# Final gate projection: extra weight buffers for the last column group, with the low-part and split loops and the closing per-token order reworked around them

A Trainium2 kernel in raw Bass, reviewed for correctness before it was run.

## The reference

~~~python
import math
import jax, jax.numpy as jnp
from jax import lax
import numpy as np
D_MODEL = 2048
BATCH = 1
SEQ = 512
DEPTH = 1
CHUNK = 64
Q_BLOCK = 128
N_HEADS = 16
Q_LORA = 512
KV_LORA = 512
QK_NOPE = 128
QK_ROPE = 64
V_HEAD = 128
MLA_WIDTH = N_HEADS * V_HEAD
ROPE_THETA = 10000.0
LRU_WIDTH = D_MODEL
LRU_BLOCKS = 16
LRU_BLOCK_DIM = LRU_WIDTH // LRU_BLOCKS
CONV_K = 4
LRU_C = 8.0
PLE_DIM = 256
EPS = 1e-6
IN_SIZES = (Q_LORA, KV_LORA, QK_ROPE, MLA_WIDTH, LRU_WIDTH, LRU_WIDTH, D_MODEL, D_MODEL)
IN_TOTAL = sum(IN_SIZES)
IN_SPLITS = tuple(int(s) for s in np.cumsum(IN_SIZES)[:-1])
kernel_name = "hybrid_mla_rglru_gated_merge"
def rms_norm(x, g):
    xf = x.astype(jnp.float32)
    y = xf * lax.rsqrt(jnp.mean(xf * xf, axis=-1, keepdims=True) + EPS)
    return (y * g.astype(jnp.float32)).astype(x.dtype)
def rope_tables(positions):
    inv_freq = ROPE_THETA ** (-jnp.arange(0, QK_ROPE, 2, dtype=jnp.float32) / QK_ROPE)
    ang = positions.astype(jnp.float32)[..., None] * inv_freq
    return jnp.cos(ang), jnp.sin(ang)
def apply_rope(x, cos, sin):
    x1, x2 = jnp.split(x, 2, axis=-1)
    c = cos.astype(x.dtype)
    s = sin.astype(x.dtype)
    return jnp.concatenate([x1 * c - x2 * s, x2 * c + x1 * s], axis=-1)
def mla_branch(q_lat, kv_lat, k_rope_raw, gate, cos, sin, q_a_norm, w_q_b, kv_a_norm, w_kv_b, w_o):
    B, S, _ = q_lat.shape
    q = (rms_norm(q_lat, q_a_norm) @ w_q_b).reshape(B, S, N_HEADS, QK_NOPE + QK_ROPE)
    q_nope, q_rope = q[..., :QK_NOPE], q[..., QK_NOPE:]
    q_rope = apply_rope(q_rope, cos[:, :, None, :], sin[:, :, None, :])
    kv = (rms_norm(kv_lat, kv_a_norm) @ w_kv_b).reshape(B, S, N_HEADS, QK_NOPE + V_HEAD)
    k_nope, v = kv[..., :QK_NOPE], kv[..., QK_NOPE:]
    k_rope = apply_rope(k_rope_raw, cos, sin)
    scale = 1.0 / math.sqrt(QK_NOPE + QK_ROPE)
    n_blk = S // Q_BLOCK
    k_chunk = jnp.arange(S) // CHUNK
    qn_b = q_nope.reshape(B, n_blk, Q_BLOCK, N_HEADS, QK_NOPE).transpose(1, 0, 2, 3, 4)
    qr_b = q_rope.reshape(B, n_blk, Q_BLOCK, N_HEADS, QK_ROPE).transpose(1, 0, 2, 3, 4)
    def attend(args):
        qn, qr, blk = args
        s = (jnp.einsum('bqhd,bkhd->bhqk', qn, k_nope)
             + jnp.einsum('bqhr,bkr->bhqk', qr, k_rope)).astype(jnp.float32) * scale
        q_chunk = (blk * Q_BLOCK + jnp.arange(Q_BLOCK)) // CHUNK
        mask = k_chunk[None, :] <= q_chunk[:, None]
        s = jnp.where(mask[None, None], s, -jnp.inf)
        pr = jax.nn.softmax(s, axis=-1).astype(v.dtype)
        return jnp.einsum('bhqk,bkhd->bqhd', pr, v)
    o = lax.map(attend, (qn_b, qr_b, jnp.arange(n_blk)))
    o = o.transpose(1, 0, 2, 3, 4).reshape(B, S, MLA_WIDTH)
    return (o * jax.nn.silu(gate)) @ w_o
def causal_dwconv(x, w, b):
    S = x.shape[1]
    xp = jnp.pad(x, ((0, 0), (CONV_K - 1, 0), (0, 0)))
    y = xp[:, 0:S, :] * w[0]
    for k in range(1, CONV_K):
        y = y + xp[:, k:k + S, :] * w[k]
    return y + b
def rglru_branch(u, gate, conv_w, conv_b, w_rg, b_rg, w_ig, b_ig, lam, w_o):
    B, S, _ = u.shape
    xc = causal_dwconv(u, conv_w, conv_b)
    xh = xc.reshape(B, S, LRU_BLOCKS, LRU_BLOCK_DIM)
    r = jax.nn.sigmoid(jnp.einsum('bshi,hij->bshj', xh, w_rg).reshape(B, S, LRU_WIDTH) + b_rg)
    i = jax.nn.sigmoid(jnp.einsum('bshi,hij->bshj', xh, w_ig).reshape(B, S, LRU_WIDTH) + b_ig)
    log_a = (-LRU_C * r.astype(jnp.float32)) * jax.nn.softplus(-lam.astype(jnp.float32))
    a = jnp.exp(log_a)
    mult = jnp.sqrt(-jnp.expm1(2.0 * log_a))
    bterm = mult * (i * xc).astype(jnp.float32)
    def combine(lhs, rhs):
        a1, b1 = lhs
        a2, b2 = rhs
        return a1 * a2, a2 * b1 + b2
    _, h = lax.associative_scan(combine, (a, bterm), axis=1)
    h = h.astype(u.dtype)
    return (h * jax.nn.silu(gate)) @ w_o
def setup_inputs(seed: int = 0) -> dict:
    key = jax.random.key(seed)
    ks = jax.random.split(key, 32)
    f32 = jnp.float32
    def nrm(k, shape, fan_in):
        return jax.random.normal(k, shape, f32) * (fan_in ** -0.5)
    def gain(k, shape):
        return 1.0 + 0.02 * jax.random.normal(k, shape, f32)
    x = jax.random.normal(ks[0], (BATCH, SEQ, D_MODEL), f32)
    p = jax.random.normal(ks[1], (DEPTH, BATCH, SEQ, PLE_DIM), f32)
    offset = jax.random.randint(ks[2], (BATCH, 1), 0, 4096, dtype=jnp.int32)
    positions = offset + jnp.arange(SEQ, dtype=jnp.int32)[None, :]
    u = jax.random.uniform(ks[3], (DEPTH, LRU_WIDTH), f32, 0.9, 0.999)
    a0 = u ** (1.0 / LRU_C)
    lru_lambda = jnp.log(a0) - jnp.log1p(-a0)
    return {
        "x": x,
        "p": p,
        "positions": positions,
        "attn_norm": gain(ks[4], (DEPTH, D_MODEL)),
        "w_in": nrm(ks[5], (DEPTH, D_MODEL, IN_TOTAL), D_MODEL),
        "q_a_norm": gain(ks[6], (DEPTH, Q_LORA)),
        "w_q_b": nrm(ks[7], (DEPTH, Q_LORA, N_HEADS * (QK_NOPE + QK_ROPE)), Q_LORA),
        "kv_a_norm": gain(ks[8], (DEPTH, KV_LORA)),
        "w_kv_b": nrm(ks[9], (DEPTH, KV_LORA, N_HEADS * (QK_NOPE + V_HEAD)), KV_LORA),
        "conv_w": nrm(ks[10], (DEPTH, CONV_K, LRU_WIDTH), CONV_K),
        "conv_b": 0.01 * jax.random.normal(ks[11], (DEPTH, LRU_WIDTH), f32),
        "w_rg": nrm(ks[12], (DEPTH, LRU_BLOCKS, LRU_BLOCK_DIM, LRU_BLOCK_DIM), LRU_BLOCK_DIM),
        "b_rg": 0.01 * jax.random.normal(ks[13], (DEPTH, LRU_WIDTH), f32),
        "w_ig": nrm(ks[14], (DEPTH, LRU_BLOCKS, LRU_BLOCK_DIM, LRU_BLOCK_DIM), LRU_BLOCK_DIM),
        "b_ig": 0.01 * jax.random.normal(ks[15], (DEPTH, LRU_WIDTH), f32),
        "lru_lambda": lru_lambda,
        "w_o_mla": nrm(ks[16], (DEPTH, MLA_WIDTH, D_MODEL), MLA_WIDTH),
        "w_o_lru": nrm(ks[17], (DEPTH, LRU_WIDTH, D_MODEL), LRU_WIDTH),
        "w_out": nrm(ks[18], (DEPTH, D_MODEL, D_MODEL), D_MODEL),
        "ple_norm": gain(ks[19], (DEPTH, D_MODEL)),
        "w_ple_gate": nrm(ks[20], (DEPTH, D_MODEL, D_MODEL), D_MODEL),
        "w_ple": nrm(ks[21], (DEPTH, PLE_DIM, D_MODEL), PLE_DIM),
        "final_norm": gain(ks[22], (D_MODEL,)),
    }
def reference(x, p, positions, attn_norm, w_in, q_a_norm, w_q_b, kv_a_norm, w_kv_b,
              conv_w, conv_b, w_rg, b_rg, w_ig, b_ig, lru_lambda,
              w_o_mla, w_o_lru, w_out, ple_norm, w_ple_gate, w_ple, final_norm):
    cos, sin = rope_tables(positions)
    for l in range(DEPTH):
        h = rms_norm(x, attn_norm[l])
        z = h @ w_in[l]
        q_lat, kv_lat, k_rope_raw, g_mla, u_lru, g_lru, m_mla, m_lru = jnp.split(z, IN_SPLITS, axis=-1)
        y_mla = mla_branch(q_lat, kv_lat, k_rope_raw, g_mla, cos, sin,
                           q_a_norm[l], w_q_b[l], kv_a_norm[l], w_kv_b[l], w_o_mla[l])
        y_lru = rglru_branch(u_lru, g_lru, conv_w[l], conv_b[l], w_rg[l], b_rg[l],
                             w_ig[l], b_ig[l], lru_lambda[l], w_o_lru[l])
        merged = jax.nn.sigmoid(m_mla) * y_mla + jax.nn.sigmoid(m_lru) * y_lru
        x = x + merged @ w_out[l]
        ple_gate = jax.nn.sigmoid(rms_norm(x, ple_norm[l]) @ w_ple_gate[l])
        x = x + (p[l] @ w_ple[l]) * ple_gate
    return rms_norm(x, final_norm)
_drawn_inputs = setup_inputs
def setup_inputs(seed=0):
    import zlib
    import numpy as np
    out = dict(_drawn_inputs(seed))
    spreads = {}
    factors = {'attn_norm': 8.0,
     'q_a_norm': 8.0,
     'kv_a_norm': 8.0,
     'conv_b': 15.438,
     'b_rg': 64.0,
     'b_ig': 64.0,
     'ple_norm': 64.0,
     'final_norm': 7.988,
     'p': 3.193,
     'w_ple_gate': 4.781,
     'w_ple': 3.193}
    for name, (base, spread) in spreads.items():
        noise = np.random.default_rng([zlib.crc32(name.encode()), seed]).standard_normal(out[name].shape)
        drawn = base * np.exp(spread * noise) if base else spread * noise
        out[name] = __import__('jax').numpy.asarray(drawn.astype(out[name].dtype))
    for name, factor in factors.items():
        out[name] = (out[name] * factor).astype(out[name].dtype)
    return out
~~~

## The kernel before

This version passed the check below.

Parts that the change does not touch are left out, as marked.

~~~python
from contextlib import ExitStack
import numpy as np
import concourse.bass as bass
from concourse import mybir
F32 = mybir.dt.float32
F32R = mybir.dt.float32r
I32 = mybir.dt.int32
ALU = mybir.AluOpType
ACT = mybir.ActivationFunctionType
AX_X = mybir.AxisListType.X
P = 128
EPS = 1e-6
LRU_C = 8.0
CHUNK = 64
QK_NOPE = 128
QK_ROPE = 64
V_HEAD = 128
ROPE_THETA = 10000.0
NEG = -2.0 ** 100
class Chain:
    def __init__(self, eng, sem):
        self.eng, self.sem, self.n = eng, sem, 0
# ... lines 23 to 34 left out
def trunk_layer(nc, x, p, positions, vectors, conv_w, w_in, w_q_b, w_kv_b, w_rg, w_ig, w_o_mla, w_o_lru,
                w_out, w_ple_gate, w_ple, final_norm, rope_const, out):
    S, D = x.shape
    PLE = p.shape[1]
    LORA = w_q_b.shape[0]
    HEADS = w_q_b.shape[1] // (QK_NOPE + QK_ROPE)
    TT = S // P
    KD = D // P
    KL = LORA // P
    KP = PLE // P
    W = 512
    NG = D // W
    RING = 4
    RAWC = 4
    SCALE = 1.0 / float(np.sqrt(QK_NOPE + QK_ROPE))
    assert S == W and TT == 4 and KD == 16 and KL == 4 and HEADS == 16 and NG == 4 and KP == 2
    COL_Q, COL_KV, COL_KR = 0, LORA, 2 * LORA
    COL_GMLA = COL_KR + QK_ROPE
    COL_U = COL_GMLA + D
    COL_GLRU = COL_U + D
    COL_M = COL_GLRU + D
    C_PLE = 0
    C_M = C_PLE + NG * KP
    C_LRU = C_M + 2 * KD
    C_M2 = C_LRU + 2 * KD
    C_LAT = C_M2 + 3 * KD
    C_U = (C_LRU, C_LRU + KD, C_M2 + KD, C_M2 + 2 * KD)
    C_M3 = C_LAT + 2 * KD
    C_QR = (C_M3 + 2 * RAWC, C_M3 + 4 * RAWC)
    C_ATT = C_M3 + KD + 2 * KL
    C_Y = C_ATT + NG * 3 * KL
    C_O = C_Y + 2 * NG * KD
    C_E = C_O + NG * KD
    C_END = C_E + NG * KD
    U_M = (5, 4)
    U_SEVEN = (6, 5)
    U_LRU = (17, 18, 21, 21)
    SET_U = (1, 0, 0, 1)
    U_M2 = 20
    U_LAT = (24, 24)
    U_M3 = 26
    U_QR = 26
    U_ATT = (27, 28)
    U_Y = (37, 38)
    U_O = (41, 42)
    SIGS, UNITS, BATCHES = 2 * NG, 6 * NG, 24 * NG
    H = S // 2
    LAG = 4
    V_ATTN, V_PLE, V_CB, V_BRG, V_BIG, V_LAM = (KD * n for n in range(6))
    V_QA, V_KVA = 6 * KD, 6 * KD + KL
    N1 = 6 * KD + 2 * KL
    V_CW = N1
    N2 = 4 * KD
    ple_scr = nc.dram_tensor("ple_scr", [NG, P, TT, W], F32).ap()
    sig_scr = nc.dram_tensor("sig_scr", [2 * NG, P, 4, S], F32).ap()
    gate_scr = nc.dram_tensor("gate_scr", [2 * NG, P, 4, S], F32).ap()
    lru_scr = nc.dram_tensor("lru_scr", [NG, P, 4, S], F32).ap()
    o_scr = nc.dram_tensor("o_scr", [NG, P, 4, S], F32).ap()
    with ExitStack() as ctx:
        def sb(name, shape, dt=F32):
            return ctx.enter_context(nc.sbuf_tensor(name, shape, dt))
        def sem(name):
            return ctx.enter_context(nc.semaphore(name))
        def lay(*tensors):
            with ExitStack() as place:
                return [place.enter_context(nc.sbuf_tensor(n, s, d)) for n, s, d in tensors]
        sb("line_pad", [P, 96])
        with ExitStack() as place:
            wblock = [place.enter_context(nc.sbuf_tensor(f"wblock{n}", [P, 4, 2 * P], F32)) for n in range(3)]
            tw1 = place.enter_context(nc.sbuf_tensor("tw1", [P, 4, 2, P], F32))
            cut2 = place.enter_context(nc.sbuf_tensor("cut2", [P, 2, 7, 2, P], F32R))
# ... lines 106 to 160 left out
            ("prob", [P, 10 * P], F32), ("pjhi", [P, 10 * P], F32R), ("pjlo", [P, 10 * P], F32R),
            ("att_pad", [P, R1 - 24 * S - 30 * P], F32), ("att_r2", [P, R2], F32),
            ("qrf", [P, HEADS // 2, S], F32), ("qr", [P, 4, S], F32R))
        _, qm0 = lay(("qm0_below", [P, R1 + R2 + 12 * S], F32), ("qm0", [P, 2, S], F32R))
        _, qm1 = lay(("qm1_below", [P, R1 + 26 * S], F32), ("qm1", [P, 2, S], F32R))
        qm = (qm0, qm1)
        ohi, olo, lhi, llo, merged = lay(
            ("ohi", [P, KD, S], F32R), ("olo", [P, KD, S], F32R),
            ("lhi", [P, KD, S], F32R), ("llo", [P, KD, S], F32R), ("merged", [P, KD, S], F32))
        x1, x1hi, mhi, mlo, x1lo = lay(
            ("x1", [P, TT, D], F32), ("x1hi", [P, KD, S], F32R),
            ("mhi", [P, KD, S], F32R), ("mlo", [P, KD, S], F32R), ("x1lo", [P, KD, S], F32R))
        _, plep, gfin = lay(("ple_r1", [P, R1], F32), ("plep", [P, NG, TT, W], F32), ("gfin", [P, D], F32))
        ps = ctx.enter_context(nc.psum_tensor("ps", [P, 8, 512], F32))
        first_landed, ple_half = sem("first_landed"), sem("ple_half")
        raw_landed = [sem("raw_landed0"), sem("raw_landed1")]
        o_landed = [sem(f"o_landed{n}") for n in range(NG)]
        swapped = [sem(f"swapped{n}") for n in range(3)]
        out_front = [sem(f"out_front{n}") for n in range(TT)]
        out_ready = [sem(f"out_ready{n}") for n in range(TT)]
        block_landed = [sem(f"block_landed{n}") for n in range(3)]
        x_landed = [sem(f"x_landed{n}") for n in range(TT)]
        released = [sem("released0"), sem("released1")]
        (hi_ready, lo_ready, chunk_used, dve_step, act_step, consts_ready, p_landed, vec_landed, turned,
         pt_hi, pt_lo, vec_ready, stage_stored, sumsq_ready, root_asked, root_ready, xs_ready, h_hi,
# ... lines 186 to 209 left out
        W11, W21, W22, T1, T3, T2, T4 = range(7)
        PRODUCTS = (W11, W21, T2, T3, T1, T4, W22)
        def place(n):
            return n % 3 if n < BATCHES - 1 else 0
        def fetched(n):
            return 64 * (n // 3 + 1) if n < BATCHES - 1 else 64 * (BATCHES // 3 + 1)
        def holder(n):
            return n - 3 if n < BATCHES - 1 else n - 2
        def quarters(n):
            return wblock[place(n)][:].rearrange("q f (k n) -> q f k n", k=2)
        def unit_group(u):
            return (sig_scr, u // 2 + 2) if u < SIGS else (gate_scr, (u - SIGS) // 2)
        def ple_stage(g):
            return stage[:] if g == 0 else sqj[:, g - 1].rearrange("q (m n) -> q m n", n=W)
        def score_at(i):
            return i * (i + 1) // 2 * P
        TURN = {0: (0, 0, 0), 1: (1, 0, 4 * P), 3: (1, 3 * P, 7 * P), 2: (2, 0, 8 * P)}
        TURN_BANKS = ((0, 0, 4 * P), (1, 4 * P, 4 * P), (2, 8 * P, 2 * P))
        qr_heads = qr[:].rearrange("q (u e) n -> q u e n", e=2)
        def head_rows(e):
            return slice(e * QK_ROPE, (e + 1) * QK_ROPE)
        def dmas_of(r):
            return 1 + r % 2 if r * RAWC < C_M else KL if r * RAWC in C_QR or C_ATT <= r * RAWC <= C_Y else 1
        def landed(c, i, stride):
            r = c // RAWC
            before = 16 * sum(dmas_of(n) for n in range(r % 2, r + 1, 2))
            return i * (16 * dmas_of(r) * stride // (2 * RAWC)) + before
        @block.sync
        def _(sp):
            sp.dma_start(praw[:], p.rearrange("(t q) n -> q t n", q=P)).then_inc(p_landed, 16)
            def slot_free(r, i=0, stride=0):
                if r >= 2:
                    sp.wait_ge(lo_ready, i * (stride * RAWC) + (r - 1) * RAWC)
            def block_rows(w, col, j):
                return w[j * RAWC * P:(j + 1) * RAWC * P, bass.ds(col, W)].rearrange("(k q) n -> q k n", q=P)
# ... lines 245 to 257 left out
            def two_groups(c0, i, sources):
                for g, (w, col) in enumerate(sources):
                    for j in range(4):
                        r = c0 // RAWC + 4 * g + j
                        slot_free(r, i, 8)
                        sp.dma_start(raw[:, r % 2], block_rows(w, col, j)).then_inc(raw_landed[r % 2], 16)
            two_groups(C_M, 0, ((w_in, COL_M), (w_in, COL_M + W)))
            for n in range(BATCHES):
                u, j = n // 4, n % 4
                col = (COL_M + 2 * W, COL_GMLA, COL_GLRU)[u // SIGS] + 2 * P * (u % SIGS)
                if n < 3:
                    sp.wait_ge(lo_ready, C_LRU - RAWC if n < 2 else C_LRU)
                else:
                    sp.wait_ge(cut_lo, holder(n) + 1)
# ... lines 272 to 283 left out
            for n, (what, j) in enumerate((("m", 0), ("m", 1), ("qr", 0), ("m", 2), ("qr", 1), ("m", 3))):
                r = C_M3 // RAWC + n
                slot_free(r)
                if what == "m":
                    sp.dma_start(raw[:, r % 2], block_rows(w_in, m2 + W, j)).then_inc(raw_landed[r % 2], 16)
                else:
                    for k in range(KL):
                        sp.dma_start(raw[:, r % 2, k].rearrange("q (h d) -> q h d", d=QK_ROPE),
                                     wq[:, k, 8 * j:8 * j + 8, QK_NOPE:]).then_inc(raw_landed[r % 2], 16)
            with sp.Fori(0, NG // 2) as i:
                for b in range(2):
                    for part, (w, d0) in enumerate(((wq, 0), (wkv, 0), (wkv, QK_NOPE))):
                        r = C_ATT // RAWC + 3 * b + part
                        slot_free(r, i, 6)
                        for k in range(KL):
                            sp.dma_start(raw[:, r % 2, k].rearrange("q (h d) -> q h d", d=P),
                                         w[:, k, bass.ds(i * 8 + 4 * b, 4), d0:d0 + P]).then_inc(raw_landed[r % 2], 16)
            r = C_Y // RAWC
            slot_free(r)
# ... lines 303 to 309 left out
            for t in range(TT):
# ... lines 311 to 313 left out
                if last:
                    sp.dma_start(out[t * P:(t + 1) * P, 0:front], x1[:, t, 0:front]).then_inc(out_stored, 16)
                sp.wait_ge(out_ready[t], 2 if last else 1)
                sp.dma_start(out[t * P:(t + 1) * P, front:], x1[:, t, front:]).then_inc(out_stored, 16)
            sp.wait_ge(out_stored, 16 * (TT + 1))
        @block.gpsimd
        def _(pool):
            pool.memset(ident[:], 0.0).then_inc(consts_ready, 1)
            pool.memset(ones[:], 1.0).then_inc(consts_ready, 1)
            pool.memset(power[:], -0.5).then_inc(power_ready, 1)
            pool.wait_ge(consts_ready, 2)
            pool.affine_select(out=ident[:], in_=ident[:], compare_op=ALU.not_equal, fill=1.0, base=0,
                               pattern=[[-1, P]], channel_multiplier=1).then_inc(consts_ready, 1)
            def low_parts(c0, i):
                for k in range(2 * RAWC):
                    pool.wait_ge(hi_ready, i * (2 * RAWC) + (c0 + k + 1))
                    pool.tensor_tensor(wlo[:, k % RING], raw[:, k // RAWC, k % RAWC],
                                       whi[:, k % RING].bitcast(F32), ALU.subtract).then_inc(lo_ready, 1)
            def ple_low(c):
                pool.wait_ge(hi_ready, c + 1)
                pool.tensor_tensor(wlo[:, c % RING], raw[:, c // RAWC, c % RAWC],
                                   whi[:, c % RING].bitcast(F32), ALU.subtract).then_inc(lo_ready, 1)
            def x_power(t):
                pool.wait_ge(root_asked, t + 1)
                pool.tensor_tensor(nrm[:, 0, 2, t:t + 1], nrm[:, 0, 0, t:t + 1], power[:], ALU.pow).then_inc(root_ready, 1)
            for c in range(RING):
                ple_low(c)
            pool.wait_ge(power_ready, 1)
            x_power(0)
            x_power(1)
            pool.wait_ge(xs_ready, 2)
            ple_low(4)
            ple_low(5)
            x_power(2)
            x_power(3)
            pool.wait_ge(xs_ready, TT)
            ple_low(6)
            ple_low(7)
            for k in range(RING):
                pool.wait_ge(hi_ready, C_M + k + 1)
                pool.tensor_tensor(wlo[:, k % RING], raw[:, k // RAWC, k % RAWC],
                                   whi[:, k % RING].bitcast(F32), ALU.subtract).then_inc(lo_ready, 1)
            with pool.Fori(0, (C_M3 - C_LRU) // (2 * RAWC)) as i:
                low_parts(C_LRU, i)
            def mask_step(n):
# ... lines 359 to 363 left out
                if which == 4 and part == 0:
                    pool.wait_ge(kr_ready, 1)
                if part == 0:
                    ins = pool.memset(tile.bitcast(F32), value)
# ... lines 368 to 372 left out
                        ins = pool.affine_select(out=tile, in_=tile.bitcast(F32), compare_op=ALU.is_ge, fill=0.0,
                                                 base=first + CHUNK - 1, pattern=[[-1, S]], channel_multiplier=P)
                ins.then_inc(mask_made, 1)
            for k in range(KD + 2 * KL):
                c = C_M3 + k
                pool.wait_ge(hi_ready, c + 1)
                pool.tensor_tensor(wlo[:, c % RING], raw[:, c // RAWC % 2, c % RAWC],
                                   whi[:, c % RING].bitcast(F32), ALU.subtract).then_inc(lo_ready, 1)
                if k < 18:
                    pool.wait_ge(lo_ready, c + 1)
                    mask_step(k)
                    pool.wait_ge(mask_made, k + 1)
            with pool.Fori(0, (C_END - C_ATT) // (2 * RAWC)) as i:
                low_parts(C_ATT, i)
            for t in range(TT):
                pool.wait_ge(root_asked, TT + 4 + t)
                pool.tensor_tensor(nrm[:, 2, 2, t:t + 1], nrm[:, 2, 1, t:t + 1], power[:], ALU.pow).then_inc(root_ready, 1)
        @block.scalar
        def _(act):
            step = Chain(act, act_step)
            def split(c, i=0, stride=0):
                if c >= C_END:
                    return
                if c == 0:
                    act.wait_ge(first_landed, 16)
                elif c == KP:
                    act.wait_ge(raw_landed[0], 16)
                elif c % RAWC == 0:
                    act.wait_ge(raw_landed[c // RAWC % 2], landed(c, i, stride))
                if c >= RING:
                    act.wait_ge(chunk_used, i * stride + (c - RING + 1))
                act.activation(whi[:, c % RING], raw[:, c // RAWC % 2, c % RAWC], ACT.Copy).then_inc(hi_ready, 1)
            act.dma_start(vrow[0:N1, 0, :], vectors).then_inc(vec_landed, 16)
            act.dma_start(vrow[0:N2, 1, :], conv_w.rearrange("k (j q) -> (k j) q", q=P)).then_inc(vec_landed, 16)
            act.dma_start(ropec[:], rope_const).then_inc(vec_landed, 16)
            def square_x(t):
                act.wait_ge(x_landed[t], 16)
                act.activation(sqj[:, t], xraw[:, t], ACT.Square, accum_out=ssq[:, 0, t:t + 1]).then_inc(sumsq_ready, 1)
            def ple_store(g):
                s, n = ((1, 1), (0, 2), (1, 2), (1, 4))[g]
                act.wait_ge(released[s], n)
                if g != 1:
                    act.wait_ge(ple_half, max(g, 1))
                act.dma_start(ple_scr[g], ple_stage(g)).then_inc(stage_stored, 16)
            def ple_out(g, s, ms):
                act.wait_ge(chunk_used, (g + 1) * KP)
                for m in ms:
                    ins = act.activation(ple_stage(g)[:, m], ps[:, 4 * s + m], ACT.Copy)
# ... lines 421 to 427 left out
            for k in range(KP):
                act.activation(pthi[:, k], ps[:, k], ACT.Copy).then_inc(pt_hi, 1)
            for c in range(RING):
                split(c)
# ... lines 432 to 455 left out
            def merge_gate(g):
                s = (g + 1) % 2
                act.wait_ge(chunk_used, C_M + (g + 1) * KD)
                act.wait_ge(stage_stored, 16 * (NG + g))
                for m in range(4):
# ... lines 461 to 464 left out
            for g in range(2):
                for k in range(KD):
# ... lines 467 to 471 left out
                    if n >= 0 and n % 2 == 0 and n < 16:
                        at = (slice(None), n // 4, slice(4 * (n // 2 % 2), 4 * (n // 2 % 2) + 4))
                        act.wait_ge(s_whole, n // 2 + 1)
                        act.activation(shi[at], swhole[at], ACT.Copy).then_inc(s_hi, 1)
                if g == 0:
                    merge_gate(0)
            def copy_first(u):
# ... lines 479 to 481 left out
                if u > SIGS:
                    act.wait_ge(z_done, u - SIGS)
                act.activation(z[:, 7], ps[:, 4 * ((u + 1) % 2), 0:H], ACT.Copy).then_inc(z_first, 1)
            def sigmoid_unit(u):
                act.wait_ge(z_ready, u + 1)
# ... lines 487 to 496 left out
            for n in range(BATCHES + 5):
                if n < BATCHES:
# ... lines 499 to 505 left out
                    act.wait_ge(block_landed[place(n)], fetched(n))
                    act.activation(cut[:, 0, W11:T1], quarters(n)[:, 0:3], ACT.Copy).then_inc(cut_whi, 1)
                if n == BATCHES:
                    act.wait_ge(cut_used, BATCHES - 1)
# ... lines 510 to 513 left out
                if n < BATCHES:
                    act.wait_ge(sums_ready, n + 1)
                    act.activation(cut[:, 0, T1:], tws[n % 2][:], ACT.Copy).then_inc(cut_thi, 1)
                if n >= 7 and n % 4 == 3:
                    sigmoid_unit(n // 4 - 1)
                if n >= 8 and n % 4 == 0:
                    store_unit(n // 4 - 2)
            def gate_weights(i):
                if i == 0:
                    act.wait_ge(graw_landed, 32)
                else:
                    act.wait_ge(gates_done, 4 * i)
                act.activation(gwhi[:], graw[:, 4 * i:4 * i + 4], ACT.Copy).then_inc(gw_hi, 1)
            def lru_x(i, t):
                act.wait_ge(xc_ready, 4 * i + t + 1)
                act.activation(xchi[:, t], xc[:, t], ACT.Copy).then_inc(xc_hi, 1)
            def lru_sigmoids(i, pair):
                for t in (2 * pair, 2 * pair + 1):
# ... lines 532 to 678 left out
            for n in range(KD + 2 * KL):
# ... lines 680 to 687 left out
                if n == 4:
                    act.wait_ge(kr_ready, 1)
                    act.activation(krhi[:], tmp[:, 4], ACT.Copy).then_inc(kr_hi, 1)
                if n == 7:
                    root(TT + 2)
# ... lines 693 to 711 left out
            for g in range(NG):
# ... lines 713 to 718 left out
                for e in range(2):
                    rows = head_rows(e)
                    act.activation(qr_heads[rows, :, e], qrf[rows, 2 * g:2 * g + 2], ACT.Copy, scale=SCALE).then_inc(qr_hi, 1)
                act.wait_ge(stage_idle, 16 * (g + 1))
                act.dma_start(stage[:], gate_scr[g]).then_inc(gate_landed, 16)
# ... lines 724 to 730 left out
                def values_hi(m):
                    if m < 3:
                        act.wait_ge(v_done, 3 * g + m + 1)
                    else:
                        act.wait_ge(chunk_used, c + 3 * KL)
                    projection_hi(g, 2, (m,))
                def exp(h, q):
# ... lines 738 to 745 left out
                def turned_hi(h, j):
                    act.wait_ge(t_done, 16 * g + 4 * h + 4 - j)
                    bank, o, n = TURN_BANKS[j]
                    act.activation(pjhi[:, o:o + n], ps[:, 4 * pt + bank, 0:n], ACT.Copy).then_inc(pj_hi, 1)
                values_hi(0)
                values_hi(1)
                for e in range(2):
                    rows = head_rows(e)
                    for u in range(2):
                        act.activation(qm[u][rows, e], qrf[rows, 2 * g + u], ACT.Copy, scale=SCALE).then_inc(qm_hi, 1)
                values_hi(2)
                exp(0, 3)
# ... lines 758 to 808 left out
            def x1_turned(g):
                for kk in range(4):
                    act.wait_ge(x1t_done, 4 * g + kk + 1)
                    k = 4 * g + kk
                    act.activation(x1hi[:, k], ps[:, 4 * ((g + 1) % 2) + kk], ACT.Copy,
                                   scale=vec[:, V_PLE + k:V_PLE + k + 1]).then_inc(x1_hi, 1)
            act.wait_ge(chunk_used, C_O)
            for t in range(TT):
                act.dma_start(x1[:, t], x[t * P:(t + 1) * P, :]).then_inc(xr_landed, 16)
# ... lines 818 to 822 left out
                        x1_turned(g - 1)
                for t in range(TT):
                    act.wait_ge(x1_ready, 4 * g + t + 1)
                    step(act.activation(stage[:, t], x1[:, t, g * W:(g + 1) * W], ACT.Square,
                                        accum_out=ssq[:, 1, NG * t + g:NG * t + g + 1]))
            act.sem_inc(sumsq_ready, 1)
            for g in range(NG):
                act.dma_start(plep[:, g], ple_scr[g]).then_inc(ple_landed, 16)
            act.dma_start(gfin[:], final_norm.partition_broadcast(P)).then_inc(ple_landed, 16)
            for g in range(NG):
                s = (g + 1) % 2
                for k in range(KD):
                    split(C_E + RING + g * KD + k)
                    if g == 0 and k == 3:
                        act.wait_ge(root_asked, TT + 3)
                        act.activation(nrm[:, 1, 2], nrm[:, 1, 1], ACT.Sqrt).then_inc(root_ready, 1)
                    if g == 0 and k == 10:
                        x1_turned(NG - 1)
                if g == NG - 1:
                    break
                act.wait_ge(chunk_used, C_E + (g + 1) * KD)
                act.wait_ge(rstd1_ready, 1)
                for t in range(TT):
                    if g:
                        act.wait_ge(x2_ready, TT * (g - 1) + t + 1)
                    act.activation(stage[:, t], ps[:, 4 * s + t], ACT.Sigmoid,
                                   scale=nrm[:, 1, 3, t:t + 1]).then_inc(egate_ready, 1)
                if g + 2 < NG:
                    act.wait_ge(egate_ready, TT * (g + 1))
                    act.sem_inc(released[s], 1)
            def last_gate(t):
                act.wait_ge(last_done, t + 1)
                act.wait_ge(x2_ready, TT * (NG - 2) + t + 1)
                act.activation(stage[:, t], ps[:, t], ACT.Sigmoid, scale=nrm[:, 1, 3, t:t + 1]).then_inc(egate_ready, 1)
            def last_square(t):
                act.wait_ge(x2_ready, TT * (NG - 1) + t + 1)
                act.activation(stage[:, t], x1[:, t, (NG - 1) * W:], ACT.Square,
                               accum_out=ssq[:, 2, NG * t + NG - 1:NG * (t + 1)]).then_inc(square_ready, 1)
            def last_scale(t):
                act.wait_ge(rstd2_ready, t + 1)
                cols = slice(0, (NG - 1) * W // (2 if t == TT - 1 else 1))
                act.activation(x1[:, t, cols], x1[:, t, cols], ACT.Copy, scale=nrm[:, 2, 3, t:t + 1]).then_inc(out_front[t], 1)
            last_gate(0)
            last_square(0)
            last_gate(1)
            last_square(1)
            last_gate(2)
            last_scale(0)
            last_gate(3)
            last_square(2)
            last_scale(1)
            last_square(3)
            last_scale(2)
            last_scale(3)
        @block.vector
        def _(dve):
            step = Chain(dve, dve_step)
            def signal(s, n=1):
                dve.sem_inc(s, n)
            def lo_of(out_, whole, hi):
                return dve.tensor_tensor(out_, whole, hi.bitcast(F32), ALU.subtract)
            def newton(y, v, t):
                step(dve.tensor_tensor(t, y, y, ALU.mult))
                step(dve.tensor_tensor(t, t, v, ALU.mult))
                step(dve.tensor_scalar(t, t, -0.5, 1.5, ALU.mult, ALU.add))
                step(dve.tensor_tensor(t, t, y, ALU.mult))
# ... lines 889 to 905 left out
            def ple_out(g, s, ms):
                dve.wait_ge(chunk_used, (g + 1) * KP)
                for m in ms:
                    ins = dve.tensor_copy(ple_stage(g)[:, m], ps[:, 4 * s + m])
# ... lines 910 to 922 left out
            def x_low(k):
                dve.wait_ge(h_hi, k + 1)
                dve.scalar_tensor_tensor(hlo[:, k], ps[:, k % 4], vec[:, V_ATTN + k:V_ATTN + k + 1],
                                         hhi[:, k].bitcast(F32), ALU.mult, ALU.subtract).then_inc(h_lo, 1)
            x_mean(0)
            x_scaled(0)
# ... lines 929 to 943 left out
            def chunk_lo(c):
                dve.wait_ge(hi_ready, c + 1)
                dve.tensor_tensor(wlo[:, c % RING], raw[:, c // RAWC % 2, c % RAWC],
                                  whi[:, c % RING].bitcast(F32), ALU.subtract).then_inc(lo_ready, 1)
            def sum_piece(f, p):
                k = slice(4 * p, 4 * p + 4, 2)
# ... lines 950 to 970 left out
            for c in range(2 * KD):
                if c == 3:
                    dve.wait_ge(stage_stored, 16 * NG)
                if c == RING:
                    dve.wait_ge(lo_ready, C_M + RING)
                if c >= RING:
                    chunk_lo(C_M + c)
# ... lines 978 to 982 left out
            def sum_step(n, k):
# ... lines 984 to 986 left out
                if k == 0:
                    dve.wait_ge(block_landed[place(n)], fetched(n))
                    if n == 1:
                        dve.wait_ge(lo_ready, C_LRU)
                    if n >= 2:
                        dve.wait_ge(cut_lo, n - 1)
# ... lines 993 to 1009 left out
            def combine(n, k):
# ... lines 1011 to 1023 left out
                elif k == 2:
                    dve.wait_ge(z_part, 3 * u + 2)
                    dve.tensor_tensor(z[:, 3:7:3], q[:, 4:5].broadcast_to([P, 2, H]), z[:, 4:6], ALU.subtract).then_inc(z_part, 1)
                else:
                    dve.wait_ge(z_part, 3 * u + 3)
# ... lines 1029 to 1109 left out
            MAGIC = 1.5 * 2.0 ** 23
# ... lines 1111 to 1113 left out
            HALF = float(np.nextafter(np.float32(np.pi), np.float32(0)))
# ... lines 1115 to 1177 left out
            def projection_lo(g, part, ms):
                hi, lo = ((qnhi, qnlo), (knhi, knlo), (vhi, vlo))[part]
                s = (part + g + 1) % 2
                for m in ms:
                    dve.wait_ge(proj_hi, 12 * g + 4 * part + m + 1)
                    step(dve.scalar_tensor_tensor(lo[:, m], ps[:, 4 * s + m], 1.0 if part else SCALE,
                                                  hi[:, m].bitcast(F32), ALU.mult, ALU.subtract), wait=m == 3)
                    if m == 3:
                        signal(released[s])
            AHEAD = 6
# ... lines 1188 to 1192 left out
            for g in range(NG):
# ... lines 1194 to 1213 left out
                def turned_lo(h, j):
                    bank, o, n = TURN_BANKS[j]
                    dve.wait_ge(pj_hi, 12 * g + 3 * h + (3 - j))
                    dve.tensor_tensor(pjlo[:, o:o + n], ps[:, 4 * pt + bank, 0:n], pjhi[:, o:o + n].bitcast(F32),
                                      ALU.subtract).then_inc(pj_lo, 1)
                def output(h):
                    dve.wait_ge(pv_done, 4 * g + h + 1)
# ... lines 1221 to 1261 left out
            def merge_lru(i):
                dve.wait_ge(chunk_used, i * (2 * KD) + (C_Y + KD))
                dve.wait_ge(sig_landed, i * 32 + 16)
                for m in range(4):
# ... lines 1266 to 1268 left out
            def merge_mla(i):
                dve.wait_ge(chunk_used, i * (2 * KD) + (C_Y + 2 * KD))
                dve.wait_ge(sig_landed, i * 32 + 32)
                for m in range(4):
# ... lines 1273 to 1301 left out
            for g in range(NG):
                dve.wait_ge(chunk_used, C_O + (g + 1) * KD)
                for t in range(TT):
                    at = x1[:, t, g * W:(g + 1) * W]
# ... lines 1306 to 1316 left out
            dve.wait_ge(ple_landed, 16 * (NG + 1))
            def join(g, t):
                dve.wait_ge(egate_ready, TT * g + t + 1)
                at = x1[:, t, g * W:(g + 1) * W]
# ... lines 1321 to 1332 left out
            step(dve.tensor_scalar(nrm[:, 2, 0], nrm[:, 2, 1], 1.0 / D, EPS, ALU.mult, ALU.add))
            def last_mean(t):
                v, w = nrm[:, 2, 1, t:t + 1], nrm[:, 1, 1, t:t + 1]
                dve.wait_ge(square_ready, t + 1)
                step(dve.tensor_scalar(v, ssq[:, 2, NG * (t + 1) - 1:NG * (t + 1)], 1.0 / D, nrm[:, 2, 0, t:t + 1], ALU.mult, ALU.add))
                signal(root_asked)
                step(dve.tensor_scalar(w, v, -0.5, None, ALU.mult))
            def last_rstd(t):
                w, y, r = nrm[:, 1, 1, t:t + 1], nrm[:, 2, 2, t:t + 1], nrm[:, 2, 3, t:t + 1]
                dve.wait_ge(root_ready, TT + 4 + t)
                step(dve.scalar_tensor_tensor(r, y, y, w, ALU.mult, ALU.mult))
                step(dve.scalar_tensor_tensor(r, r, 1.5, y, ALU.add, ALU.mult))
                signal(rstd2_ready)
            def last_columns(t):
                at = x1[:, t, (NG - 1) * W:]
                dve.scalar_tensor_tensor(at, at, nrm[:, 2, 3, t:t + 1], gfin[:, (NG - 1) * W:],
                                         ALU.mult, ALU.mult).then_inc(out_ready[t], 1)
            join(NG - 1, 0)
            last_mean(0)
            join(NG - 1, 1)
            last_rstd(0)
            last_columns(0)
            last_mean(1)
            join(NG - 1, 2)
            last_rstd(1)
            last_columns(1)
            join(NG - 1, 3)
            last_mean(2)
            last_rstd(2)
            last_mean(3)
            last_columns(2)
            last_rstd(3)
            at = x1[:, TT - 1, (NG - 1) * W // 2:(NG - 1) * W]
            dve.tensor_scalar(at, at, nrm[:, 2, 3, TT - 1:TT], None, ALU.mult).then_inc(out_ready[TT - 1], 1)
            last_columns(TT - 1)
        @block.tensor
        def _(pe):
            def mm(o, l, r, start, stop):
                return pe.matmul(o, l, r, start=start, stop=stop)
            def features(s, slot, ahi, alo, first, last):
                for m in range(4):
                    o = ps[:, 4 * s + m]
                    h, l = whi[:, slot, m * P:(m + 1) * P], wlo[:, slot, m * P:(m + 1) * P]
                    mm(o, h, ahi, first, False)
                    mm(o, h, alo, False, False)
                    ins = mm(o, l, ahi, False, last)
                return ins
            def tokens(s, slot, ahi, alo, first, last):
                for m in range(4):
                    o = ps[:, 4 * s + m]
# ... lines 1383 to 1390 left out
            def chunk(c, what, s, ahi, alo, k, kn, i=0, stride=0):
                pe.wait_ge(lo_ready, i * stride + (c + 1))
                what(s, c % RING, ahi, alo, k == 0, k == kn - 1).then_inc(chunk_used, 1)
            def take(s):
                claim(s, use[s])
# ... lines 1396 to 1540 left out
            def next_chunk(g, k, ms):
                c = C_ATT + 3 * KL * (g + 1) + k
                if ms == (3,):
                    pe.wait_ge(lo_ready, c + 1)
                for m in ms:
                    hi, lo, kn = ahead(g, k, m)
# ... lines 1547 to 1551 left out
                if ms[-1] == 0:
                    ins.then_inc(chunk_used, 1)
            take(1)
            for k in range(KL):
                chunk(C_ATT + k, features, 1, qlhi[:, k], qllo[:, k], k, KL)
            for g in range(NG):
# ... lines 1558 to 1565 left out
                if g == 0:
                    take(ks)
                    pe.wait_ge(lat_lo, 2 * KL)
                pe.wait_ge(lo_ready, c + KL + 1)
                for m in range(3):
                    keys(m)
                if g:
                    take(ks)
                keys(3).then_inc(chunk_used, 1)
                for k in range(1, KL):
                    chunk(c + KL + k, features, ks, kvhi[:, k], kvlo[:, k], k, KL)
                def new_values(k, m):
                    if m == 0:
                        pe.wait_ge(lo_ready, c + 2 * KL + k + 1)
                    o = ps[:, 4 * pt + m]
                    h, l = kvhi[:, k, m * P:(m + 1) * P], kvlo[:, k, m * P:(m + 1) * P]
# ... lines 1582 to 1635 left out
                for k in range(KL):
                    new_values(k, 3).then_inc(chunk_used, 1)
                scores(0, 1)
                scores(0, 0)
# ... lines 1640 to 1684 left out
                claim((g + 1) % 2, use[(g + 1) % 2])
                use[(g + 1) % 2] += 1
                for kk in range(4):
                    k = 4 * g + kk
                    for t in range(TT):
                        ins = pe.transpose(ps[:, 4 * ((g + 1) % 2) + kk, t * P:(t + 1) * P], x1[:, t, k * P:(k + 1) * P], ident[:])
                    ins.then_inc(x1t_done, 1)
            for part, (c0, hi, lo, done) in enumerate(((C_O, mhi, mlo, m_split), (C_E, x1hi, x1lo, x1_lo))):
                for g in range(NG):
                    claim((g + 1) % 2, use[(g + 1) % 2])
                    use[(g + 1) % 2] += 1
                    last = part and g == NG - 1
                    for k in range(KD - RING if last else KD):
                        pe.wait_ge(done, k + 1)
                        chunk(c0 + g * KD + k, tokens, (g + 1) % 2, hi[:, k], lo[:, k], k, KD)
                        if k == 6 and (g or part) and not (part and g):
                            turn_x1(g - 1 if g else NG - 1)
            for t in range(TT):
                for k in range(KD - RING, KD):
                    if t == 0:
                        pe.wait_ge(lo_ready, C_END - KD + k + 1)
                    slot = (C_E + (NG - 1) * KD + k) % RING
                    h, l = x1hi[:, k, t * P:(t + 1) * P], x1lo[:, k, t * P:(t + 1) * P]
                    mm(ps[:, t], h, whi[:, slot], False, False)
                    mm(ps[:, t], h, wlo[:, slot], False, False)
                    ins = mm(ps[:, t], l, whi[:, slot], False, k == KD - 1)
                ins.then_inc(last_done, 1)
def kernel(**inputs):
    import concourse.bacc as bacc
    from concourse.bass_utils import run_bass_kernel_spmd
    nc = bacc.Bacc("TRN2", target_bir_lowering=False, num_devices=1)
    half = QK_ROPE // 2
    freq = (ROPE_THETA ** (-np.arange(0, QK_ROPE, 2, dtype=np.float32) / np.float32(QK_ROPE))).astype(np.float32)
    rows = np.arange(P)
    sign = np.where(rows // half % 2 == 0, 1.0, -1.0).astype(np.float32)
    rope_const = np.stack([freq[rows % half], sign, -sign], 1)
    names = ["x", "p", "positions", "vectors", "conv_w", "w_in", "w_q_b", "w_kv_b", "w_rg", "w_ig", "w_o_mla",
             "w_o_lru", "w_out", "w_ple_gate", "w_ple", "final_norm"]
# ... lines 1723 to 1727 left out
    for name in names:
# ... lines 1729 to 1731 left out
        args.append(nc.dram_tensor("in_" + name, a.shape, mybir.dt.from_np(a.dtype), kind="ExternalInput").ap())
    arrays["in_rope_const"] = np.ascontiguousarray(rope_const)
    args.append(nc.dram_tensor("in_rope_const", rope_const.shape, F32, kind="ExternalInput").ap())
    shape = np.asarray(inputs["x"]).shape
    out = nc.dram_tensor("out", shape[1:], F32, kind="ExternalOutput").ap()
# ... lines 1737 to 1740 left out
~~~

## The change

The last group of the gate projection finishes token by token, so the weight chunks of its closing passes must all be resident at once. The change adds six high and six low chunk buffers in dead space after `gfin`. Ten of the sixteen chunks can then be held for the token-major tail, where four could before. ScalarE and GpSimd get dedicated code for these sixteen chunks. The closing gate, square, norm and scale steps now run one token tile at a time.

~~~diff
--- before.py
+++ after.py
@@ -45,8 +45,10 @@
     W = 512
     NG = D // W
     RING = 4
     RAWC = 4
+    EXTRA = 6
+    ALONE = KD - RING - EXTRA
     SCALE = 1.0 / float(np.sqrt(QK_NOPE + QK_ROPE))
     assert S == W and TT == 4 and KD == 16 and KL == 4 and HEADS == 16 and NG == 4 and KP == 2
     COL_Q, COL_KV, COL_KR = 0, LORA, 2 * LORA
     COL_GMLA = COL_KR + QK_ROPE
@@ -65,8 +67,9 @@
     C_Y = C_ATT + NG * 3 * KL
     C_O = C_Y + 2 * NG * KD
     C_E = C_O + NG * KD
     C_END = C_E + NG * KD
+    C_LAST = C_END - KD
     U_M = (5, 4)
     U_SEVEN = (6, 5)
     U_LRU = (17, 18, 21, 21)
     SET_U = (1, 0, 0, 1)
@@ -169,9 +172,11 @@
             ("lhi", [P, KD, S], F32R), ("llo", [P, KD, S], F32R), ("merged", [P, KD, S], F32))
         x1, x1hi, mhi, mlo, x1lo = lay(
             ("x1", [P, TT, D], F32), ("x1hi", [P, KD, S], F32R),
             ("mhi", [P, KD, S], F32R), ("mlo", [P, KD, S], F32R), ("x1lo", [P, KD, S], F32R))
-        _, plep, gfin = lay(("ple_r1", [P, R1], F32), ("plep", [P, NG, TT, W], F32), ("gfin", [P, D], F32))
+        _, plep, gfin, whi_end, wlo_end = lay(
+            ("ple_r1", [P, R1], F32), ("plep", [P, NG, TT, W], F32), ("gfin", [P, D], F32),
+            ("whi_end", [P, EXTRA, W], F32R), ("wlo_end", [P, EXTRA, W], F32R))
         ps = ctx.enter_context(nc.psum_tensor("ps", [P, 8, 512], F32))
         first_landed, ple_half = sem("first_landed"), sem("ple_half")
         raw_landed = [sem("raw_landed0"), sem("raw_landed1")]
         o_landed = [sem(f"o_landed{n}") for n in range(NG)]
@@ -218,8 +223,10 @@
         def quarters(n):
             return wblock[place(n)][:].rearrange("q f (k n) -> q f k n", k=2)
         def unit_group(u):
             return (sig_scr, u // 2 + 2) if u < SIGS else (gate_scr, (u - SIGS) // 2)
+        def end_place(k, ring, end):
+            return end[:, k - ALONE] if ALONE <= k < ALONE + EXTRA else ring[:, k % RING]
         def ple_stage(g):
             return stage[:] if g == 0 else sqj[:, g - 1].rearrange("q (m n) -> q m n", n=W)
         def score_at(i):
             return i * (i + 1) // 2 * P
@@ -381,10 +388,15 @@
                 if k < 18:
                     pool.wait_ge(lo_ready, c + 1)
                     mask_step(k)
                     pool.wait_ge(mask_made, k + 1)
-            with pool.Fori(0, (C_END - C_ATT) // (2 * RAWC)) as i:
+            with pool.Fori(0, (C_LAST - C_ATT) // (2 * RAWC)) as i:
                 low_parts(C_ATT, i)
+            for k in range(KD):
+                c = C_LAST + k
+                pool.wait_ge(hi_ready, c + 1)
+                pool.tensor_tensor(end_place(k, wlo, wlo_end), raw[:, c // RAWC % 2, c % RAWC],
+                                   end_place(k, whi, whi_end).bitcast(F32), ALU.subtract).then_inc(lo_ready, 1)
             for t in range(TT):
                 pool.wait_ge(root_asked, TT + 4 + t)
                 pool.tensor_tensor(nrm[:, 2, 2, t:t + 1], nrm[:, 2, 1, t:t + 1], power[:], ALU.pow).then_inc(root_ready, 1)
         @block.scalar
@@ -404,8 +416,19 @@
                 act.activation(whi[:, c % RING], raw[:, c // RAWC % 2, c % RAWC], ACT.Copy).then_inc(hi_ready, 1)
             act.dma_start(vrow[0:N1, 0, :], vectors).then_inc(vec_landed, 16)
             act.dma_start(vrow[0:N2, 1, :], conv_w.rearrange("k (j q) -> (k j) q", q=P)).then_inc(vec_landed, 16)
             act.dma_start(ropec[:], rope_const).then_inc(vec_landed, 16)
+            def split_last(k):
+                if k >= KD:
+                    return
+                c = C_LAST + k
+                if c % RAWC == 0:
+                    act.wait_ge(raw_landed[c // RAWC % 2], landed(c, 0, 0))
+                if k < ALONE:
+                    act.wait_ge(chunk_used, c - RING + 1)
+                elif k >= ALONE + EXTRA:
+                    act.wait_ge(chunk_used, c - RING - EXTRA + 1)
+                act.activation(end_place(k, whi, whi_end), raw[:, c // RAWC % 2, c % RAWC], ACT.Copy).then_inc(hi_ready, 1)
             def square_x(t):
                 act.wait_ge(x_landed[t], 16)
                 act.activation(sqj[:, t], xraw[:, t], ACT.Square, accum_out=ssq[:, 0, t:t + 1]).then_inc(sumsq_ready, 1)
             def ple_store(g):
@@ -831,9 +854,12 @@
             act.dma_start(gfin[:], final_norm.partition_broadcast(P)).then_inc(ple_landed, 16)
             for g in range(NG):
                 s = (g + 1) % 2
                 for k in range(KD):
-                    split(C_E + RING + g * KD + k)
+                    if g == NG - 1:
+                        split_last(RING + k)
+                    else:
+                        split(C_E + RING + g * KD + k)
                     if g == 0 and k == 3:
                         act.wait_ge(root_asked, TT + 3)
                         act.activation(nrm[:, 1, 2], nrm[:, 1, 1], ACT.Sqrt).then_inc(root_ready, 1)
                     if g == 0 and k == 10:
@@ -861,20 +887,12 @@
             def last_scale(t):
                 act.wait_ge(rstd2_ready, t + 1)
                 cols = slice(0, (NG - 1) * W // (2 if t == TT - 1 else 1))
                 act.activation(x1[:, t, cols], x1[:, t, cols], ACT.Copy, scale=nrm[:, 2, 3, t:t + 1]).then_inc(out_front[t], 1)
-            last_gate(0)
-            last_square(0)
-            last_gate(1)
-            last_square(1)
-            last_gate(2)
-            last_scale(0)
-            last_gate(3)
-            last_square(2)
-            last_scale(1)
-            last_square(3)
-            last_scale(2)
-            last_scale(3)
+            for t in range(TT):
+                last_gate(t)
+                last_square(t)
+                last_scale(t)
         @block.vector
         def _(dve):
             step = Chain(dve, dve_step)
             def signal(s, n=1):
@@ -1346,23 +1364,14 @@
             def last_columns(t):
                 at = x1[:, t, (NG - 1) * W:]
                 dve.scalar_tensor_tensor(at, at, nrm[:, 2, 3, t:t + 1], gfin[:, (NG - 1) * W:],
                                          ALU.mult, ALU.mult).then_inc(out_ready[t], 1)
-            join(NG - 1, 0)
-            last_mean(0)
-            join(NG - 1, 1)
-            last_rstd(0)
-            last_columns(0)
-            last_mean(1)
-            join(NG - 1, 2)
-            last_rstd(1)
-            last_columns(1)
-            join(NG - 1, 3)
-            last_mean(2)
-            last_rstd(2)
-            last_mean(3)
-            last_columns(2)
-            last_rstd(3)
+            for t in range(TT):
+                join(NG - 1, t)
+                last_mean(t)
+                last_rstd(t)
+                if t < TT - 1:
+                    last_columns(t)
             at = x1[:, TT - 1, (NG - 1) * W // 2:(NG - 1) * W]
             dve.tensor_scalar(at, at, nrm[:, 2, 3, TT - 1:TT], None, ALU.mult).then_inc(out_ready[TT - 1], 1)
             last_columns(TT - 1)
         @block.tensor
@@ -1693,22 +1702,22 @@
                 for g in range(NG):
                     claim((g + 1) % 2, use[(g + 1) % 2])
                     use[(g + 1) % 2] += 1
                     last = part and g == NG - 1
-                    for k in range(KD - RING if last else KD):
+                    for k in range(ALONE if last else KD):
                         pe.wait_ge(done, k + 1)
                         chunk(c0 + g * KD + k, tokens, (g + 1) % 2, hi[:, k], lo[:, k], k, KD)
                         if k == 6 and (g or part) and not (part and g):
                             turn_x1(g - 1 if g else NG - 1)
             for t in range(TT):
-                for k in range(KD - RING, KD):
+                for k in range(ALONE, KD):
                     if t == 0:
-                        pe.wait_ge(lo_ready, C_END - KD + k + 1)
-                    slot = (C_E + (NG - 1) * KD + k) % RING
+                        pe.wait_ge(lo_ready, C_LAST + k + 1)
+                    wh, wl = end_place(k, whi, whi_end), end_place(k, wlo, wlo_end)
                     h, l = x1hi[:, k, t * P:(t + 1) * P], x1lo[:, k, t * P:(t + 1) * P]
-                    mm(ps[:, t], h, whi[:, slot], False, False)
-                    mm(ps[:, t], h, wlo[:, slot], False, False)
-                    ins = mm(ps[:, t], l, whi[:, slot], False, k == KD - 1)
+                    mm(ps[:, t], h, wh, False, False)
+                    mm(ps[:, t], h, wl, False, False)
+                    ins = mm(ps[:, t], l, wh, False, k == KD - 1)
                 ins.then_inc(last_done, 1)
 def kernel(**inputs):
     import concourse.bacc as bacc
     from concourse.bass_utils import run_bass_kernel_spmd
~~~

## The check

The check is the build for the chip, then a run in the instruction-level simulator with its race detector on. The run must end, and the outputs must be finite and agree with the reference within bounds. The ways it can end:

A. it passes
B. a data race: two accesses to the same memory (SBUF, PSUM or DRAM) that nothing orders, a PSUM bank conflict among them
C. a semaphore race: a wait that different increments can meet, or an increment or clear that is not ordered with a wait and can change what the wait sees
D. deadlock or hang: instructions wait on each other for ever, whether the build finds the cycle, the simulator stops, or the run times out
E. NaN or inf turns up in an output or on the way
F. wrong values: finite, but they differ from the reference by more than the check allows
G. a read of memory that was never written or still holds another tile's data, or an access out of bounds
H. the build refuses the kernel: no space, an operand or instruction that the hardware rules do not allow, or a check of the builder such as low-precision accumulation
I. the chip stops the program with an error

## The review, before the run

With the given sizes, `C_ATT`=176, `C_O`=352, `C_E`=416, `C_END`=480, `C_LAST`=464, `EXTRA`=6 and `ALONE`=6.

**Ring reuse in the last group (least trusted).** `end_place` sends k=6..11 to the new buffers and every other k to `ring[:, k % RING]`. The ring slots are therefore used as follows:
- slot 0: k=0, 4, 12
- slot 1: k=1, 5, 13
- slot 2: k=2, 14
- slot 3: k=3, 15

For k>=12, `split_last` waits on `act.wait_ge(chunk_used, c - RING - EXTRA + 1)`:

| k | wait value | last k proven read | slot | previous holder |
|---|---|---|---|---|
| 12 | `C_LAST`+3 | 2 | 0 | 4, needs `C_LAST`+5 |
| 13 | `C_LAST`+4 | 3 | 1 | 5, needs `C_LAST`+6 |
| 14 | `C_LAST`+5 | 4 | 2 | 2, covered |
| 15 | `C_LAST`+6 | 5 | 3 | 3, covered |

The wait belongs to a ring that resumes at `(k - EXTRA) % RING`. Because 6 is not a multiple of 4, the code's `k % RING` names another slot. The write of `whi[:, 0]` for k=12 needs only chunk 2 finished, while PE may still be reading `whi[:, 0]` for chunk 4. k=13 stands the same way against chunk 5.

Other paths that might order the two:
- The raw block for k=12 (r=119) waits in `slot_free` for `lo_ready` >= 472, which is the low parts through k=7. k=6 and k=7 go to `whi_end` with no `chunk_used` wait, so this says nothing about PE reaching chunk 4.
- ScalarE's earlier splits for k=4 and k=5 prove only chunks 0 and 1 used.
- GpSimd waits only on `hi_ready`, so its `wlo[:, 0]` and `wlo[:, 1]` writes inherit the same gap.

Nothing closes it. The write-after-read is unordered whatever the simulated timing turns out to be. If the timing overlaps, chunk 4 or 5 would also be multiplied with the wrong weights.

**Counts, no deadlock.** The GpSimd loop runs (464-176)/8 = 36 trips, then 16 single chunks, so `lo_ready` still ends at 480. `split` covers `C_LAST`+0..3 from group 2, and `split_last(4..15)` covers the rest. PE raises `chunk_used` to `C_LAST`+6, and the largest wait is exactly that. `landed(c, 0, 0)` matches the earlier calls.

**New buffers.** `plep`, `gfin` and the two new tensors occupy 8192+2048+3072+3072 = 16384 words after `R1`. The definition of `R1` is not shown. `plep` must clear `x1` and `x1hi`, so `R1` is at least 16384. At that value the new tensors end exactly at the end of `mlo`, before `x1lo`. `mlo` was last read in the `C_O` group, and PE's later `chunk_used` counts order that before the new writes. Each new slot is written once, with no reuse.

**Raw buffer.** `raw[:, c // RAWC % 2, c % RAWC]` has the right parity (`C_LAST`/4 = 116). Reload still waits for the low parts, which follow the high parts.

**PE tail.** At t=0 it waits for `lo_ready` of each k, and later t reuse resident data. k=0 opens each bank and k=15 closes it. `x1_lo` was fully awaited in group 0 of this projection. Each token tile has its own PSUM bank, and `last_done` orders the read.

**Tail reorder.** Gate(t) leads to join(t), square(t), mean(t), the GpSimd power, rstd(t), then scale(t). Each wait points to an earlier step of the same t or to independent PE work, so there is no cycle. `last_square` overwrites `stage[:, t]` after `x2_ready`, and `last_columns` writes after `square_ready`. `out_ready` for the last tile still gets two increments.

**Numerics and rules.** The split arithmetic and the product terms are unchanged. No new operand kind appears.

Chances: A 6%, B 84%, C 1%, D 2%, E 1%, F 4%, G 1%, H 1%, I 0%.

Forecast: B.

## The result

The version failed with a data race.

~~~text
RaceCondition: Single-core race (core 0)
WRITE(whi) without proper synchronization with prior op READ(whi) which is PE instruction #10628, but this WRITE is only synchronized with PE instructions through #10604.
Prior Instruction I-18488 :  PE Matmult out=[dt.float32@ps_set+1536:[[4096, 128], [1, 512]]] in=[dt.float32r@whi_set:[[2048, 128], [1, 512]], dt.float32r@x1lo_set+2432:[[8192, 128], [1, 128]]] start_tensor_calc=False stop_tensor_calc=False tile_size=(128, 128) tile_position=(0, 0)  update:S[chunk_used]++1
Current Instruction I-4038 : ACT Activation wait:S[chunk_used]>=467 out=[dt.float32r@whi_set:[[2048, 128], [1, 512]]] in=[dt.float32@raw_set+2048:[[4096, 128], [1, 512]], 0, 1, 0] func=ActivationFunctionType.Copy  update:S[hi_ready]++1
~~~

## The repair

A later version passed the same check. Against the failing version:

~~~diff
--- before.py
+++ after.py
@@ -219,19 +219,21 @@
         def fetched(n):
             return 64 * (n // 3 + 1) if n < BATCHES - 1 else 64 * (BATCHES // 3 + 1)
         def holder(n):
             return n - 3 if n < BATCHES - 1 else n - 2
         def quarters(n):
             return wblock[place(n)][:].rearrange("q f (k n) -> q f k n", k=2)
         def unit_group(u):
             return (sig_scr, u // 2 + 2) if u < SIGS else (gate_scr, (u - SIGS) // 2)
         def end_place(k, ring, end):
-            return end[:, k - ALONE] if ALONE <= k < ALONE + EXTRA else ring[:, k % RING]
+            if ALONE <= k < ALONE + EXTRA:
+                return end[:, k - ALONE]
+            return ring[:, (k - EXTRA if k >= ALONE else k) % RING]
         def ple_stage(g):
             return stage[:] if g == 0 else sqj[:, g - 1].rearrange("q (m n) -> q m n", n=W)
         def score_at(i):
             return i * (i + 1) // 2 * P
         TURN = {0: (0, 0, 0), 1: (1, 0, 4 * P), 3: (1, 3 * P, 7 * P), 2: (2, 0, 8 * P)}
         TURN_BANKS = ((0, 0, 4 * P), (1, 4 * P, 4 * P), (2, 8 * P, 2 * P))
         qr_heads = qr[:].rearrange("q (u e) n -> q u e n", e=2)
         def head_rows(e):
             return slice(e * QK_ROPE, (e + 1) * QK_ROPE)
~~~

## Why

The fault is a disagreement between the slot that `end_place` picks and the count that `split_last` waits for. The failing `end_place` ends with `else ring[:, k % RING]`. `split_last` waits for k>=12 with `act.wait_ge(chunk_used, c - RING - EXTRA + 1)`.

The wait is the right one for a ring that skips the six chunks held in `whi_end`. Such a ring puts chunk k where chunk k-10 was: 12 after 2, 13 after 3, 14 after 4, 15 after 5. The slot formula does not skip them. Chunk 12 gets 12 % 4 = 0, whose last holder is chunk 4. Chunk 13 gets slot 1, whose last holder is chunk 5. The slot and the wait would agree if `EXTRA` were a multiple of 4, and 6 is not.

The tool's message decodes to exactly this pair. `C_LAST` is 464.

- **The write.** It waits for `chunk_used` >= 467, and 476 - 4 - 6 + 1 = 467, so c is 476 and k is 12. Its input `raw_set+2048` is `raw[:, 1, 0]`, which 476 // 4 % 2 = 1 and 476 % 4 = 0 give. Its output `whi_set` with no offset is slot 0.
- **The read.** `x1lo_set+2432` is 4*512 + 3*128, so it is chunk 4 and token tile 3. `ps_set+1536` is bank 3, the last tile of set 0, and `update:S[chunk_used]++1` marks the end of the chunk.
- **The gap.** 467 increments cover chunks up to `C_LAST`+2. Most of `tokens` is left out above; at three matmuls per token tile, as in the printed PE tail, a chunk is 12 matmuls. The distance from #10604 to #10628 is 24, which fits chunks 3 and 4 lying beyond the wait.

No other printed line closes the gap. The raw block of chunk 12 waits for `lo_ready` 472, which is the low part of chunk 7. Chunks 6 and 7 go to the new buffers without a `chunk_used` wait, so their low parts do not show that PE has read chunk 4.

By the same arithmetic, chunk 13 against chunk 5 is unordered. So are the GpSimd writes of `wlo` slots 0 and 1, which wait only on `hi_ready`. The message names only the first pair. Chunks 14 and 15 were safe: slots 2 and 3 were last held by chunks 2 and 3, and their waits reach past those.

The repair changes only `end_place`, to `return ring[:, (k - EXTRA if k >= ALONE else k) % RING]`. Now 12, 13, 14, 15 take slots 2, 3, 0, 1, last held by 2, 3, 4, 5. The unchanged waits of 467, 468, 469 and 470 prove precisely those chunks read.

ScalarE, GpSimd and the PE tail all take the slot from `end_place`, so writers and readers move together. The `wlo` slots are covered too, since each low part follows its high part. This is a cure, not a silencing: no wait was moved and the ordering now holds by count. The first branch of the helper is the same test written as an `if`, and does not matter.

Leaving the slots alone and raising the waits of chunks 12 and 13 to 469 and 470 should also order both pairs (not run). The evidence does not settle whether the failing version's values would have come out wrong.

## On a chip

Yes, it could do harm. The Trainium skill's page "Trainium Architecture — The Big Picture" says that engines run independently and that unsynchronised access to the same memory is a real hazard, so ScalarE could put chunk 12's weights in slot 0 while PE still multiplies chunk 4, giving finite wrong gate values in the last column group, which the final norm can carry into a token's other columns. Whether ScalarE gets that far ahead on a chip is not shown.

## The review in hindsight

The forecast was right. The deciding step was to list the slot that each k really lands in beside the chunk that each wait proves read, and to see "12 | `C_LAST`+3 | 2 | 0 | 4, needs `C_LAST`+5". The tool named that pair: wait 467, slot 0, chunk 4.

The review then looked for any other ordering through `slot_free`, the earlier splits and GpSimd, and ruled each out, the first two by number. It also traced the cause to 6 not being a multiple of 4, which the repaired slot formula takes into account.

Its checks of the counts and the placement of the new buffers agree with the later run, since the repaired version passes with those lines unchanged.

## What to carry to other kernels

When some items of a ring sequence are diverted to other buffers, derive the slot index and the reuse wait from the same running position. Write a table of item, slot, previous holder of that slot, and last item proven read by the wait; any row where the proven item comes before the holder is a race unless something else orders the two. Be wary when the number diverted is not a multiple of the ring length, because the old modulo then names a different slot. Check the companion buffer too if its writer is ordered only through the first writer's semaphore.
